# A change to a kernel

A Trainium2 kernel in Tile. Each change is traced through the code before it is run; then its result is given, and at the end why.

## The inputs

From the reference program:

~~~python
D_MODEL = 1024
BATCH = 1
SEQ = 512
DEPTH = 1
HEAD_DIM = 64
N_HEADS = D_MODEL // HEAD_DIM
DIL_HEADS = N_HEADS // 2
SB_HEADS = N_HEADS - DIL_HEADS
DIL_WIDTH = DIL_HEADS * HEAD_DIM
SB_WIDTH = SB_HEADS * HEAD_DIM
QKV_WIDTH = 3 * DIL_WIDTH + 3 * SB_WIDTH
DILATED_BRANCHES = ((128, 1), (512, 4), (2048, 16))
ROPE_DIM = HEAD_DIM // 4
ROPE_THETA = 500000.0
Q_BLOCK = 128
PEER_HEADS = 8
N_SUBKEYS = 128
N_EXPERTS = N_SUBKEYS * N_SUBKEYS
PEER_KEY_DIM = 256
PEER_TOPK = 16
TOKEN_BLOCK = 128
LN_EPS = 1e-5
DEEPNORM_ALPHA = (2.0 * DEPTH) ** 0.25
DEEPNORM_BETA = (8.0 * DEPTH) ** -0.25
kernel_name = "hybrid_dilated_stickbreak_peer_deepnorm"
_drawn_inputs = setup_inputs
def setup_inputs(seed: int = 0) -> dict:
    key = jax.random.key(seed)
    ks = jax.random.split(key, 12)
    f32 = jnp.float32
    x = jax.random.normal(ks[0], (BATCH, SEQ, D_MODEL), f32)
    col_scale = jnp.concatenate([
        jnp.ones((2 * DIL_WIDTH,), f32), jnp.full((DIL_WIDTH,), DEEPNORM_BETA, f32),
        jnp.ones((2 * SB_WIDTH,), f32), jnp.full((SB_WIDTH,), DEEPNORM_BETA, f32)])
    w_in = jax.random.normal(ks[1], (DEPTH, D_MODEL, QKV_WIDTH), f32) * (D_MODEL ** -0.5) * col_scale
    w_out = jax.random.normal(ks[2], (DEPTH, D_MODEL, D_MODEL), f32) * (D_MODEL ** -0.5) * DEEPNORM_BETA
    ln1_g = 1.0 + 0.02 * jax.random.normal(ks[3], (DEPTH, D_MODEL), f32)
    ln1_b = 0.02 * jax.random.normal(ks[4], (DEPTH, D_MODEL), f32)
    peer_wq = jax.random.normal(ks[5], (DEPTH, D_MODEL, PEER_HEADS * PEER_KEY_DIM), f32) * (D_MODEL ** -0.5)
    peer_sub_keys = jax.random.normal(ks[6], (DEPTH, PEER_HEADS, 2, N_SUBKEYS, PEER_KEY_DIM // 2), f32) \
        * ((PEER_KEY_DIM // 2) ** -0.5)
    peer_u = jax.random.normal(ks[7], (DEPTH, N_EXPERTS, D_MODEL), f32) * (D_MODEL ** -0.5)
    peer_v = jax.random.normal(ks[8], (DEPTH, N_EXPERTS, D_MODEL), f32) * DEEPNORM_BETA * (PEER_HEADS ** -0.5)
    ln2_g = 1.0 + 0.02 * jax.random.normal(ks[9], (DEPTH, D_MODEL), f32)
    ln2_b = 0.02 * jax.random.normal(ks[10], (DEPTH, D_MODEL), f32)
    return {"x": x, "w_in": w_in, "w_out": w_out, "ln1_g": ln1_g, "ln1_b": ln1_b,
            "peer_wq": peer_wq, "peer_sub_keys": peer_sub_keys, "peer_u": peer_u,
            "peer_v": peer_v, "ln2_g": ln2_g, "ln2_b": ln2_b}
def setup_inputs(seed=0):
    import zlib
    import numpy as np
    out = dict(_drawn_inputs(seed))
    spreads = {}
    factors = {}
    for name, (base, spread) in spreads.items():
        noise = np.random.default_rng([zlib.crc32(name.encode()), seed]).standard_normal(out[name].shape)
        drawn = base * np.exp(spread * noise) if base else spread * noise
        out[name] = __import__('jax').numpy.asarray(drawn.astype(out[name].dtype))
    for name, factor in factors.items():
        out[name] = (out[name] * factor).astype(out[name].dtype)
    return out
~~~

## The kernel

This version passes the check below. Parts that the changes do not touch are left out, as marked.

~~~python
from contextlib import ExitStack
from itertools import cycle
import numpy as np
import concourse.bass as bass
import concourse.tile as tile
from concourse import mybir
from concourse._compat import with_exitstack
F32 = mybir.dt.float32
F32R = mybir.dt.float32r
BF16 = mybir.dt.bfloat16
I32 = mybir.dt.int32
U32 = mybir.dt.uint32
AF = mybir.ActivationFunctionType
OP = mybir.AluOpType
AX = mybir.AxisListType
PSUM = bass.MemoryType.PSUM
P = 128
S = 512
D = 1024
KD = D // P
NT = S // P
HD = 64
NH = 8
PH = 8
TOPK = 16
NSEL = PH * TOPK
ALPHA = float(np.float32(2.0 ** 0.25))
EPS = 1e-5
NEG = -1.0e30
FMIN = -3.0e38
CUTS = [16, 8, 5, 4, 3, 2, 2, 2] + [1] * 8
OFFS = [sum(CUTS[:i]) for i in range(16)]
NCAND = sum(CUTS)
# ... lines 34 to 46 left out
        with np.errstate(divide="ignore"):
# ... lines 48 to 50 left out
    tri = np.where(t >= s, -1.0, 0.0).astype(np.float32)
# ... lines 52 to 58 left out
PARTS = (0,), (1, 2, 3)
SPAN = slice(0, P), slice(P, S)
ND = S - 2 * P
GRP = 16
NG32 = ND // GRP
CG = 8
TG = 4
LEAD = 30
KT = 6
MIXB = (6, 4, 4)
PRE0 = 72
QGATH = 3
QH = 2
PRE1 = 7
GSTEP = 24
GBUF = 3
GB1, GB2, GB3 = 5, 4, 2
NG = 4 * P
GEND = P - 8
WBUF = 4
GST = 64
MAGIC = 12582912.0
PRE = 2 * P - 8
@with_exitstack
def build(ctx, nc, tc, a):
    def open_pool(stack, name, side, bufs=1, space=None):
        kw = {"space": space} if space is not None else {}
        return stack.enter_context(tc.tile_pool(name=name, bufs=bufs, side=side, **kw))
# ... lines 87 to 101 left out
    work = open_pool(qs, "work", "left", 2)
    qws = ExitStack()
    qw = open_pool(qws, "qw", "left")
    def high(pool, src, shape, nm, bufs=2):
        hi = pool.tile(shape, F32R, name=nm + "h", bufs=bufs)
        lo = pool.tile(shape, F32R, name=nm + "l", bufs=bufs)
        nc.scalar.activation(hi, src, AF.Copy)
        return hi, lo
    def low(src, parts):
        nc.vector.tensor_sub(parts[1], src, parts[0].bitcast(F32))
    def mm3(ps, ah, al, bh, bl, first, last, **kw):
        nc.tensor.matmul(ps, ah, bh, start=first, stop=False, **kw)
        nc.tensor.matmul(ps, ah, bl, start=False, stop=False, **kw)
        nc.tensor.matmul(ps, al, bh, start=False, stop=last, **kw)
    def wload(src, shape):
        w = wst.tile(shape, F32, name="w", bufs=WBUF)
        nc.sync.dma_start(w, src)
        parts = high(wsp, w, shape, "w")
        low(w, parts)
        return parts
    mm_banks = cycle(("m0", "m1", "m2"))
    def bank(nm):
        if nm == "mm":
            nm = next(mm_banks)
        return (ps_h if nm == "h" else ps_f).tile([P, 512], F32, name=nm, bufs=2 if nm == "h" else 1)
    def half_stats(r, st, i):
        nc.vector.bn_stats(st[:, i], r[:, i * 512:(i + 1) * 512])
    def stats_tile():
        return keep.tile([P, 2, 6], F32, name="st", bufs=4)
    def stats(st):
        s_ = stats_steps(st)
        next(s_)
        return next(s_)
    def stats_steps(st):
        mv = keep.tile([P, 2], F32, name="mv", bufs=2)
        nc.vector.bn_aggr(mv, st.rearrange("p a b -> p (a b)"))
        w = keep.tile([P, 4], F32, name="lw", bufs=2)
        nc.vector.tensor_scalar_add(w[:, 0:1], mv[:, 1:2], EPS)
        nc.scalar.activation(w[:, 1:2], w[:, 0:1], AF.Ln)
        nc.scalar.activation(w[:, 2:3], w[:, 1:2], AF.Exp, scale=-0.5)
        yield mv
        nc.vector.tensor_mul(w[:, 3:4], w[:, 2:3], w[:, 2:3])
        nc.vector.tensor_mul(w[:, 3:4], w[:, 3:4], w[:, 0:1])
        nc.vector.tensor_scalar(w[:, 3:4], w[:, 3:4], -0.5, 1.5, op0=OP.mult, op1=OP.add)
        nc.vector.tensor_mul(w[:, 2:3], w[:, 2:3], w[:, 3:4])
        yield mv, w[:, 2:3]
    def transpose4(src, nm="tr"):
        tr = bank(nm).rearrange("p (j t) -> p j t", j=4)
        for j in range(4):
            nc.tensor.transpose(tr[:, j], src[:, j * P:(j + 1) * P], ident)
        return tr
    nc.scalar.preload_act_table_set("natural_log_exp_and_others")
    ones = const.tile([P, 1], F32, name="ones")
    nc.vector.memset(ones, 1.0)
    x2 = keep.tile([P, NT, D], F32, name="x2")
    gate0 = keep.tile([P, NSEL], F32, name="gate0")
    eidx = [[keep.tile([P, NSEL // 2], I32, name=f"eidx{t}{e}") for e in range(2)] for t in range(2)]
    hg = keep.tile([P, NSEL], F32, name="hg")
    gate1 = keep.tile([P, NSEL], F32, name="gate1")
    hg1 = keep.tile([P, NSEL], F32, name="hg1")
    gd = tc.dram_tile([P, P // CG - 1, NG32 - 1, CG, GRP], F32, name="gd")
    xh = xsp.tile([P, KD, S - P], F32R, name="x2h")
    xl = xsp.tile([P, KD, S - P], F32R, name="x2l")
    x0f = xsp.tile([P, KD, P], F32, name="x0f")
    o0f = xsp.tile([P, KD, P], F32, name="o0f")
    kA = qkv.tile([P, 4, S], F32, name="kA")
    kB = qkv.tile([P, 4, S], F32, name="kB")
    qA, qB = {}, {}
    v = qkv.tile([P, NT, D], F32, name="v")
    ident = const.tile([P, P], F32, name="c_ident")
    cs = qw.tile([P, NT, 32], F32, name="c_cs")
    small = const.tile([P, 48 + P], F32, name="c_small")
    iota = small[:, 48:]
    smallb = const.tile([P, 48], BF16, name="smallb")
    def xs(tb, k):
        sl = slice((tb - 1) * P, tb * P)
        return xh[:, k, sl], xl[:, k, sl]
    def split_x(k, t):
        nc.scalar.activation(xh[:, k], t, AF.Copy)
        nc.vector.tensor_sub(xl[:, k], t, xh[:, k].bitcast(F32))
    def rotary(q, tb):
        c_ = cs[:, tb, None, :]
        t1 = qw.tile([P, NH, 16], F32, name="t1")
        t2 = qw.tile([P, NH, 16], F32, name="t2")
        nc.vector.tensor_mul(t1, q[:, :, 0:16], c_[:, :, 0:16].to_broadcast([P, NH, 16]))
        nc.vector.tensor_mul(t2[:, :, 0:8], q[:, :, 8:16], c_[:, :, 16:24].to_broadcast([P, NH, 8]))
        nc.vector.tensor_mul(t2[:, :, 8:16], q[:, :, 0:8], c_[:, :, 24:32].to_broadcast([P, NH, 8]))
        nc.vector.tensor_add(q[:, :, 0:16], t1, t2)
    def turn(q, dst):
        tr = bank("tr").rearrange("p (j t) -> p j t", j=4)
        for j in range(4):
            nc.tensor.transpose(tr[:, j], q[:, 2 * j:2 * j + 2].rearrange("p h d -> p (h d)"), ident)
        nc.scalar.activation(dst, tr, AF.Copy)
    GROUPS = ("rot", kA, 1.0), ("tok", 0, 1.0), ("rot", qA, -0.125), ("t", kB, 1.0), ("tok", 512, 1.0), ("t", qB, 0.125)
    def target(g, pair):
        dst = GROUPS[g][1]
        if isinstance(dst, dict):
            dst[pair] = qkv.tile([P, 4, len(PARTS[pair]) * P], F32, name=f"q{'AB'[dst is qB]}{pair}")
            return dst[pair]
        return dst if isinstance(dst, int) else dst[:, :, SPAN[pair]]
    def place_tok(tb, kind, dst, scale, ps):
        if kind == "tok":
            nc.scalar.activation(v[:, tb, dst:dst + 512], ps, AF.Copy)
            return
        q = qw.tile([P, NH, HD], F32, name="q", bufs=2)
        nc.scalar.activation(q.rearrange("p h d -> p (h d)"), ps, AF.Copy, scale=scale)
        if kind == "rot":
            rotary(q, tb)
        turn(q, dst)
    def project_block0():
        for g, (kind, _, scale) in enumerate(GROUPS):
            dst = target(g, 0)
            ps = bank("mm")
            wd, kn = (256, 4) if kind == "t" else (512, 2)
            for i in range(4):
                ch, kq = (i // 2, i % 2) if kind == "t" else (0, i)
                w = wst.tile([P, kn, wd], F32, name="w", bufs=WBUF)
                src = a["w_in"][g, i].rearrange("p (k c) -> p k c", k=kn)
                if g == i == 0:
                    for k in range(2):
                        (nc.scalar, nc.sync)[k].dma_start(w[:, k], src[:, k])
                        (nc.sync, nc.scalar)[k].dma_start(x0f[:, 2 * k:2 * k + 2], a["xT"][:, 2 * k:2 * k + 2, :P])
                    nc.scalar.dma_start(x0f[:, 4:], a["xT"][:, 4:, :P])
                else:
                    nc.sync.dma_start(w, src)
                for k in range(kn):
                    kk = kn * kq + k
                    nc.tensor.matmul(ps[:, ch * wd:(ch + 1) * wd], x0f[:, kk], w[:, k], start=kk == 0, stop=kk == KD - 1)
                yield
            if g == 0:
                for t, n_ in ((ident, "c_ident"), (cs, "c_cs"), (small, "c_small")):
                    nc.gpsimd.dma_start(t, a[n_])
            place_tok(0, kind, dst, scale, ps)
    def project_in():
        tbs = PARTS[1]
        n = len(tbs)
        for g, (kind, _, scale) in enumerate(GROUPS):
            dst = target(g, 1)
            pst = None if kind == "t" else [bank("mm") for _ in range(n)]
            wd, kn = (256, 4) if kind == "t" else (512, 2)
            for i in range(4):
                ch, kq = (i // 2, i % 2) if kind == "t" else (0, i)
                if g == 0:
                    for k in range(2):
                        t = qw.tile([P, 3 * P], F32, name="xt", bufs=2)
                        nc.sync.dma_start(t, a["xT"][:, 2 * kq + k, P:])
                        split_x(2 * kq + k, t)
                wh, wl = wload(a["w_in"][g, i].rearrange("p (k c) -> p k c", k=kn), [P, kn, wd])
                if kind == "t" and kq == 0:
                    pst = [bank("mm") for _ in range(2)]
                for k in range(kn):
                    kk = kn * kq + k
                    if kind == "t":
                        for j in range(2):
                            sl = slice(j * P, (j + 1) * P)
                            mm3(pst[j][:, :n * P], wh[:, k, sl], wl[:, k, sl], xh[:, kk], xl[:, kk], kk == 0, kk == KD - 1)
                    else:
                        for t in range(n):
                            mm3(pst[t], *xs(tbs[t], kk), wh[:, k], wl[:, k], kk == 0, kk == KD - 1)
                    if k < kn - 1:
                        yield
                if kind == "t" and kq == 1:
                    for j in range(2):
                        nc.scalar.activation(dst[:, 2 * ch + j], pst[j][:, :n * P], AF.Copy, scale=scale)
                yield
            if kind != "t":
                for t in range(n):
                    place_tok(tbs[t], kind, dst if kind == "tok" else dst[:, :, t * P:(t + 1) * P], scale, pst[t])
    def group(tb):
        st = {"po": bank("h")}
        for n_ in ("nm", "z", "rz"):
            st[n_] = work.tile([P, NH], F32, name=n_, bufs=3)
        return st
    def head_a(tb, h, st, tag):
        n = (tb + 1) * P
        rows = slice((h % 2) * 64, (h % 2) * 64 + 64)
        ps = bank(tag)
        nc.tensor.matmul(ps[:, :n], qA[tb > 0][rows, h // 2, max(tb - 1, 0) * P:max(tb, 1) * P], kA[rows, h // 2, :n], start=True, stop=True)
        yield
        s_ = work.tile([P, 512], F32, name="su", bufs=5)
        nc.vector.tensor_tensor_reduce(s_[:, :n], ps[:, :n], maska[:, (3 - tb) * P:], 1.0, 3.0e38,
                                       op0=OP.add, op1=OP.min, accum_out=st["nm"][:, h:h + 1])
        yield
        nc.scalar.activation(s_[:, :n], s_[:, :n], AF.Exp, bias=st["nm"][:, h:h + 1], scale=-1.0, accum_out=st["z"][:, h:h + 1])
        yield
        tr = ps.rearrange("p (b t) -> p b t", b=4)
        for kb in range(tb + 1):
            nc.tensor.transpose(tr[:, kb], s_[:, kb * P:(kb + 1) * P], ident)
        yield
        pT = s_.rearrange("p (b t) -> p b t", b=4)
        nc.scalar.activation(pT[:, :tb + 1], tr[:, :tb + 1], AF.Copy)
        yield
        for kb in range(tb + 1):
            nc.tensor.matmul(st["po"][:, h * HD:(h + 1) * HD], pT[:, kb], v[:, kb, h * HD:(h + 1) * HD], start=kb == 0, stop=kb == tb)
        yield
    def head_b(tb, h, st, tag):
        n = (tb + 1) * P
        rows = slice((h % 2) * 64, (h % 2) * 64 + 64)
        ps = bank(tag).rearrange("p (b t) -> p b t", b=4)
        for kb in range(tb + 1):
            nc.tensor.matmul(ps[:, kb], kB[rows, h // 2, kb * P:(kb + 1) * P], qB[tb > 0][rows, h // 2, max(tb - 1, 0) * P:max(tb, 1) * P],
                             start=kb == 0, stop=False, skip_group_check=True)
        nc.tensor.matmul(ps[:, tb], identb, maskb, start=False, stop=True, skip_group_check=True)
        yield
        zf = ps.rearrange("p b t -> p (b t)")[:, :n]
        u = work.tile([P, 512], F32, name="su", bufs=5)
        nc.scalar.activation(u[:, :n], zf, AF.Abs)
        nc.scalar.activation(u[:, :n], u[:, :n], AF.Exp, scale=-1.0)
        nc.scalar.activation(u[:, :n], u[:, :n], AF.Ln, bias=ones)
        yield
        nc.vector.scalar_tensor_tensor(u[:, :n], zf, 0.0, u[:, :n], op0=OP.max, op1=OP.add)
        yield
        nc.tensor.matmul(zf, tri, u[:, :n], start=False, stop=tb == 0, skip_group_check=True)
        for j in range(1, tb + 1):
            nc.tensor.matmul(zf[:, :n - j * P], mones, u[:, j * P:n], start=False, stop=j == tb, skip_group_check=True)
        yield
        nc.scalar.activation(u[:, :n], zf, AF.Exp)
        yield
        at = u.rearrange("p (b t) -> p b t", b=4)
        for kb in range(tb + 1):
            nc.tensor.matmul(st["po"][:, h * HD:(h + 1) * HD], at[:, kb], v[:, kb, 512 + h * HD:512 + (h + 1) * HD], start=kb == 0, stop=kb == tb)
        yield
    def close_a(st):
        o = work.tile([P, 512], F32, name="o", bufs=3)
        nc.vector.reciprocal(st["rz"], st["z"])
        nc.vector.tensor_mul(o.rearrange("p (h d) -> p h d", h=NH), st["po"].rearrange("p (h d) -> p h d", h=NH), st["rz"][:, :, None].to_broadcast([P, NH, HD]))
        return o
    def close_b(st):
        o = work.tile([P, 512], F32, name="o", bufs=3)
        nc.scalar.activation(o, st["po"], AF.Copy)
        return o
    def heads(tb, done, one, close, k0):
        st = group(tb)
        for h in range(NH):
            for _ in one(tb, h, st, next(tags)):
                pass
            yield
        done.append((close(st), tb, k0))
    def heads_a(tb, done):
        return heads(tb, done, head_a, close_a, 0)
    def heads_b(tb, done):
        return heads(tb, done, head_b, close_b, 4)
    def xcol(tb, ks):
        return x1[:, ks] if tb == 1 else xf[:, ks, (tb - 2) * P:(tb - 1) * P]
    def place(done):
        for o, tb, k0 in done:
            tr = transpose4(o)
            if tb:
                nc.scalar.activation(xcol(tb, slice(k0, k0 + 4)), tr, AF.Copy)
                continue
            nc.scalar.activation(o0f[:, k0:k0 + 4], tr, AF.Copy)
        done.clear()
    def epilogue(kind, tb, st):
        o = (close_a if kind == "a" else close_b)(st)
        yield
        place([(o, tb, 0 if kind == "a" else 4)])
        yield
    def attend_a(tb):
        done = []
        yield from heads_a(tb, done)
        place(done)
    def attend_b(tb):
        done = []
        yield from heads_b(tb, done)
        place(done)
    def x0(ks):
        return x0f[:, ks]
    def until(main, side, ratio):
        n = 0
        for _ in main:
            n += 1
            while n >= ratio:
                n -= ratio
                next(side, None)
    def chain(*steps):
        for s_ in steps:
            yield from s_
    def run(*steps):
        ratio = steps[-1] if isinstance(steps[-1], tuple) else (1,) * len(steps)
        for _ in mix(*steps[:len(ratio)], ratio):
            pass
    def mix(*steps):
        ratio = steps[-1]
        live = [(s_, r) for s_, r in zip(steps, ratio)]
        while live:
            for s_, r in list(live):
                for _ in range(r):
                    if next(s_, s_) is s_:
                        live.remove((s_, r))
                        break
                    yield
    def head(steps, n):
        for _ in range(n):
            if next(steps, steps) is steps:
                return
            yield
    sts = {}
    top, topi = {}, {}
    def add_out(tb, c, ps):
        sl = slice(c * 512, (c + 1) * 512)
        nc.vector.scalar_tensor_tensor(x2[:, tb, sl], x2[:, tb, sl], ALPHA, ps, op0=OP.mult, op1=OP.add)
        if c == 0:
            sts[tb] = stats_tile()
        half_stats(x2[:, tb], sts[tb], c)
    def wraw(src, shape):
        w = wst.tile(shape, F32, name="w", bufs=WBUF)
        nc.sync.dma_start(w, src)
        return w
    def project_first():
        for c in range(2):
            ps = bank("h")
            for kq in range(4):
                w = wraw(a["w_out"][c, kq], [P, 2, 512])
                for k in range(2):
                    kk = 2 * kq + k
                    nc.tensor.matmul(ps, o0f[:, kk], w[:, k], start=kk == 0, stop=kk == KD - 1)
                yield
            add_out(0, c, ps)
    wo, ln1 = {}, []
    def load_out():
        for c in range(2):
            for kq in range(4):
                wo[c, kq] = wop.tile([P, 2, 512], F32, name=f"wo{c}{kq}")
                nc.scalar.dma_start(wo[c, kq], a["w_out"][c, kq])
                yield
        for n in ("ln1_g", "ln1_b"):
            ln1.append(wop.tile([P, D], F32, name=n))
            nc.scalar.dma_start(ln1[-1], a[n].to_broadcast([P, D]))
            yield
    def project_out(tb):
        for c in range(2):
            ps = bank(("m2", "tr")[c])
            for kq in range(4):
                for k in range(2):
                    kk = 2 * kq + k
                    nc.tensor.matmul(ps, xcol(tb, kk), wo[c, kq][:, k], start=kk == 0, stop=kk == KD - 1)
                yield
            if c == 0:
                yield
            add_out(tb, c, ps)
    def normalize(tb):
        t = [] if tb == 0 else ln1
        if tb == 0:
            for n in ("ln1_g", "ln1_b"):
                t.append(wst.tile([P, D], F32, name="w", bufs=WBUF))
                nc.sync.dma_start(t[-1], a[n].to_broadcast([P, D]))
        r = x2[:, tb]
        s_ = stats_steps(sts[tb])
        mv = next(s_)
        halves = [slice(g * 512, (g + 1) * 512) for g in range(2)]
        for sl in halves:
            nc.vector.scalar_tensor_tensor(r[:, sl], r[:, sl], mv[:, 0:1], t[0][:, sl], op0=OP.subtract, op1=OP.mult)
        if tb:
            yield
        mv, rs = next(s_)
        for sl in halves:
            nc.vector.scalar_tensor_tensor(r[:, sl], r[:, sl], rs, t[1][:, sl], op0=OP.mult, op1=OP.add)
        yield
        for g in range(2):
            tr = transpose4(r[:, g * 512:(g + 1) * 512], "a" if g and tb == 0 else "tr")
            ks = slice(4 * g, 4 * g + 4)
            if tb:
                nc.scalar.activation(xcol(tb, ks), tr, AF.Copy)
            else:
                nc.scalar.activation(x0(ks), tr, AF.Copy)
        yield
    def topk16(tb, i, sc):
        for _ in topk_ops(tb, i, sc):
            pass
    def topk_ops(tb, i, sc):
        s2 = rq.tile([P, P], F32, name="s2", bufs=3)
        nc.vector.max(top[tb][:, i, 0:8], sc)
        yield
        nc.vector.max_index(topi[tb][:, i, 0:8], top[tb][:, i, 0:8], sc)
        yield
        nc.vector.match_replace(s2, top[tb][:, i, 0:8], sc, FMIN)
        yield
        nc.vector.max(top[tb][:, i, 8:16], s2)
        yield
        nc.vector.max_index(topi[tb][:, i, 8:16], top[tb][:, i, 8:16], s2)
        yield
    def keys(c):
        skT = rq.tile([P, 2, P], F32, name="skT", bufs=2)
        nc.sync.dma_start(skT, a["skT"][:, 2 * c:2 * c + 2])
        return skT
    def tops(tbs):
        for tb in tbs:
            p = r1 if tb == 1 else rp
            top[tb] = p.tile([P, 16, 16], F32, name=f"top{tb}")
            topi[tb] = p.tile([P, 16, 16], U32, name=f"topi{tb}")
    def query_first():
        tops((0,))
        ws = [wraw(a["peer_wq"][:, 0, kh], [P, 4, 256]) for kh in range(2)]
        for c in range(8):
            skT = keys(c)
            sc = rq.tile([P, 3, P], F32, name="sc", bufs=2)
            for j in range(2):
                sl = slice(j * P, (j + 1) * P)
                ps = bank("h")[:, :P]
                for kk in range(KD):
                    nc.tensor.matmul(ps, ws[kk // 4][:, kk % 4, sl], x0(kk), start=kk == 0, stop=kk == KD - 1)
                qT = rq.tile([P, 3 * P], F32, name="qT", bufs=2)[:, :P]
                nc.scalar.activation(qT, ps, AF.Copy)
                psc = bank("ab"[j])[:, :P]
                nc.tensor.matmul(psc, qT, skT[:, j], start=True, stop=True)
                nc.scalar.activation(sc[:, j], psc, AF.Copy)
            if c < 7:
                ws = [wraw(a["peer_wq"][:, c + 1, kh], [P, 4, 256]) for kh in range(2)]
            for j in range(2):
                topk16(0, 2 * c + j, sc[:, j])
            yield
    wqt, skt, qps, qts, scs = {}, {}, {}, {}, {}
    def load_q(c):
        if c < 8:
            for kh in range(2):
                wqt[c, kh] = wq.tile([P, 4, 256], F32, name="wq", bufs=4)
                nc.sync.dma_start(wqt[c, kh], a["peer_wq"][:, c, kh])
            skt[c] = keys(c)
    def q_mm(it, tbs):
        c, j = it // 2, it % 2
        fresh = it not in qps
        if fresh:
            qps[it] = bank("ab"[j])[:, :3 * P]
        for kk in range(KD):
            w = wqt[c, kk // 4][:, kk % 4, j * P:(j + 1) * P]
            rows = [(slice(P, 3 * P), xf[:, kk])] if 2 in tbs else []
            if 1 in tbs:
                rows.append((slice(0, P), x1[:, kk]))
            for n, (sl, x_) in enumerate(rows):
                nc.tensor.matmul(qps[it][:, sl], w, x_, start=fresh and kk == n == 0, stop=kk == KD - 1, skip_group_check=True)
    def q_copy(it):
        qts[it] = rq.tile([P, 3 * P], F32, name="qT", bufs=2)
        nc.scalar.activation(qts[it], qps.pop(it), AF.Copy)
    def q_scores(it):
        qT, skT = qts.pop(it), skt[it // 2]
        psc = bank(("m0", "m1")[it % 2])[:, :3 * P]
        for t in range(3):
            sl = slice(t * P, (t + 1) * P)
            nc.tensor.matmul(psc[:, sl], qT[:, sl], skT[:, it % 2], start=True, stop=True)
        scs[it] = rq.tile([P, 3, P], F32, name="sc", bufs=3)
        nc.scalar.activation(scs[it].rearrange("p t n -> p (t n)"), psc, AF.Copy)
    def route_steps(tb, h0=0, n=PH):
        hs = slice(h0, h0 + n)
        ks = slice(h0 * 16, (h0 + n) * 16)
        NK = n * 16
        def rt(shape, nm, dt=F32):
            return rq.tile(shape, dt, name=nm, bufs=1)
# ... lines 549 to 561 left out
        def best_ops(h):
            c2 = rq.tile([P, NCAND], F32, name="c2", bufs=2)
            nc.vector.max(best[:, h, 0:8], cand[:, h])
            yield
            nc.vector.max_index(posu[:, h, 0:8], best[:, h, 0:8], cand[:, h])
            yield
            nc.vector.match_replace(c2, best[:, h, 0:8], cand[:, h], FMIN)
            yield
            nc.vector.max(best[:, h, 8:16], c2)
            yield
            nc.vector.max_index(posu[:, h, 8:16], best[:, h, 8:16], c2)
            yield
# ... lines 574 to 595 left out
        HS = H2 * 16
        big = [P, H2, 16, 16]
        for e in range(n // H2):
# ... lines 599 to 602 left out
            ge = (rq if tb else wst).tile([P, HS, 16], F32, name="w", bufs=1 if tb else WBUF)
# ... lines 604 to 610 left out
        nc.vector.reduce_sum(gz, gt_, axis=AX.X)
# ... lines 612 to 634 left out
        tr = bank("tr").rearrange("p (j t) -> p j t", j=4)
        for j, s_ in enumerate((i1, i2, gt_.rearrange("p h k -> p (h k)"))):
            nc.tensor.transpose(tr[:, j], s_, ident)
        s1 = rp.tile([P, P], BF16, name="s1", bufs=2)
        sg = rp.tile([P, 2, P], F32, name="sg", bufs=2)
# ... lines 640 to 642 left out
        yield
    def load_x2():
        for tb in range(NT):
            nc.sync.dma_start(x2[:, tb], a["x"][tb * P:(tb + 1) * P])
            yield
# ... lines 648 to 651 left out
    def gather(n):
        tb, kind, j = n // (2 * P), n // P % 2, n % P
        if n < PRE0:
            pool, nm, more = g3, "g3", GB3
        else:
            pool, nm, more = (g2[0], "g2", GB2) if g2 else (None, None, 0)
        if n % (GB1 + more) < GB1:
            pool, nm, more = gat, "g", GB1
        u = pool.tile([P, D], F32, name=nm, bufs=more)
        nc.gpsimd.indirect_dma_start(out=u, out_offset=None, in_=a["peer_v" if kind else "peer_u"],
                                     in_offset=bass.IndirectOffsetOnAxis(ap=eidx[tb][j // 64][:, j % 64:j % 64 + 1], axis=0))
        return u
    def gather_use(n, u):
        tb, kind, j = n // (2 * P), n // P % 2, n % P
        gate_, hs = sets[tb]
# ... lines 667 to 682 left out
    done = issued = 0
    limit = 0
    def gathers(n):
        nonlocal done, issued
        while done < n:
            ahead_ = GB1 + (GB2 if g2 else GB3 if issued < PRE0 else 0)
            while issued < min(done + ahead_ - 1, limit):
                gus[issued] = gather(issued)
                issued += 1
            gather_use(done, gus.pop(done))
            done += 1
            yield
    pb = project_block0()
    run(head(pb, 12))
    def wcl(name, shape):
        t = work.tile(shape, F32, name=name, bufs=1)
        nc.gpsimd.dma_start(t, a[name])
        return t
    maska = wcl("c_maska", [P, NT * P])
    tri = wcl("c_tri", [P, P])
    maskbf = work.tile([P, 512], F32, name="su", bufs=5)[:, :P]
    nc.gpsimd.dma_start(maskbf, a["c_maskb"])
    identb = work.tile([P, P], BF16, name="identb", bufs=1)
    nc.vector.tensor_copy(identb, ident)
    nc.vector.tensor_copy(smallb, small[:, :48])
    maskb = work.tile([P, P], BF16, name="maskb", bufs=1)
    nc.vector.tensor_copy(maskb, maskbf)
    mones = work.tile([P, P], F32, name="mones", bufs=1)
    nc.vector.memset(mones, -1.0)
    us, usp, gls, vs, vsp, acts, gts, gate = {}, {}, {}, {}, {}, {}, {}, {}
    steps = [(tb, t) for tb in (2, 3) for t in range(0, P, TG)]
    NS = len(steps)
    hot1, hot, hot2, gps, stages = {}, {}, {}, {}, {}
    def one_hot_b(s):
        if s < NS:
            tb, t = steps[s]
            hot1[s] = gb.tile([P, P, TG], BF16, name="o1b", bufs=GBUF)
            nc.vector.tensor_tensor(hot1[s], gate[tb][0][:, None, t:t + TG].to_broadcast([P, P, TG]), iob, op=OP.is_equal)
    def one_hot_2(s):
        if s < NS:
            tb, t = steps[s]
            hot2[s] = gb.tile([P, TG, P], F32, name="o2")
            nc.vector.tensor_tensor(hot2[s], gate[tb][1][:, 0, t:t + TG, None].to_broadcast([P, TG, P]),
                                    iota[:, None, :].to_broadcast([P, TG, P]), op=OP.is_equal)
    def gated(s):
        if s < NS:
            tb, t = steps[s]
            o1b = hot1.pop(s)
            hot[s] = gb.tile([P, TG, P], F32, name="o1", bufs=GBUF)
            for j in range(TG):
                nc.scalar.activation(hot[s][:, j], o1b[:, :, j], AF.Copy, scale=gate[tb][1][:, 1, t + j:t + j + 1])
    def g_mm(s):
        o1, o2 = hot.pop(s), hot2.pop(s)
        gps[s] = bank(("a", "b", "mm", "mm", "mm")[s % 5])
        for j in range(TG):
            nc.tensor.matmul(gps[s][:, j * P:(j + 1) * P], o2[:, j], o1[:, j], start=True, stop=True)
    def g_out(s):
        gi, t0 = s * TG // GRP, s * TG % GRP
        if t0 == 0:
            stages[0] = stg.tile([P, P, GRP], F32, name="stage") if gi < NG32 - 1 else glast
        nc.scalar.activation(stages[0][:, :, t0:t0 + TG], gps.pop(s).rearrange("p (j i) -> p i j", j=TG), AF.Copy)
        if t0 + TG == GRP and gi < NG32 - 1:
            for i, e in ((CG, GST), (GST, P)):
                nc.sync.dma_start(gd[:, i // CG - 1:e // CG - 1, gi], stages[0][:, i:e].rearrange("p (g c) t -> p g c t", c=CG))
            nc.scalar.activation(gts[0][:, gi], stages[0][:, :CG], AF.Copy)
    def load_u(c):
        if c < P:
            us[c] = wst.tile([P, KD, P], F32, name="w", bufs=WBUF)
            nc.sync.dma_start(us[c], a["uT"][c])
    def gelu(c, ps):
        if c % 2 == 0:
            gls[c // 2] = up.tile([P, 2, ND], F32, name="gl", bufs=LEAD // 2 + 2)
        nc.scalar.activation(gls[c // 2][:, c % 2], ps[:, :ND], AF.Gelu)
    hps = {}
    def h_part(c, k0, k1):
        if k0 == 0:
            hps[c] = ps_h.tile([P, 512], F32, name="h", bufs=2)
        for k in range(k0, k1):
            nc.tensor.matmul(hps[c][:, :ND], us[c][:, k], xf[:, k], start=k == 0, stop=k == KD - 1)
        if k1 == KD:
            del us[c]
    def h_mm(c):
        if c < P:
            h_part(c, 0, KD)
            gelu(c, hps.pop(c))
    ahead = iter([(c, k) for c in range(LEAD) for k in range(KD)])
    def run_ahead(n):
        out = None
        for _ in range(n):
            nxt_ = next(ahead, None)
            if nxt_ is None:
                break
            c, k = nxt_
            if k == 0:
                load_u(c + 3)
                if c and c - 1 in hps:
                    out = c - 1
            h_part(c, k, k + 1)
        if out is not None:
            gelu(out, hps.pop(out))
    tags = cycle("ab")
    proj = project_in()
    run(pb, attend_a(0), load_x2(), (3, 2, 1))
    tags = cycle(("a", "b", "mm", "mm", "mm"))
    run(attend_b(0))
    run(project_first())
    tags = cycle("ab")
    norm = normalize(0)
    next(norm)
    run(head(proj, 3))
    run(norm)
    first = query_first()
    run(head(first, 4))
    run(first, route_steps(0, 0, 4), (1, 6))
    rest = []
    limit = PRE0 + GB1 - 1
    early = gathers(PRE0)
    until(mix(route_steps(0, 4, 4), head(early, PRE1), (2, 1)), proj, 1)
    run(head(early, 12), head(proj, 8), (3, 2))
    run(early, proj, chain(*(heads_a(tb, rest) for tb in PARTS[1])), MIXB)
    qws.close()
    rqs.close()
    xf = open_pool(ctx, "xfp", "right").tile([P, KD, 2 * P], F32, name="xf")
    g2.append(open_pool(ctx, "g2", "right"))
    yg.append(g2[0].tile([P, D], F32, name="yg"))
# ... lines 808 to 810 left out
    x1 = open_pool(wqs, "x1p", "right").tile([P, KD, P], F32, name="x1")
# ... lines 812 to 814 left out
    gs = gathers(NG)
    place(rest)
    def load_g(c):
        if c < P and c % CG == 0:
            gts[c // CG] = gtp.tile([P, NG32 - 1, CG, GRP], F32, name="gt")
            if c:
                nc.sync.dma_start(gts[c // CG], gd[:, c // CG - 1])
    def load_v(c):
        if c >= P:
            return
        vs[c] = vq.tile([P, D], F32, name="v", bufs=3)
        nc.sync.dma_start(vs[c], a["peer_v"][c * P:(c + 1) * P])
    with tc.manual_schedule():
        def take(n):
            for _ in head(gs, n):
                pass
        tasks = [("b", tb, h) for tb in (3, 2, 1) for h in range(NH)]
        NTASK = len(tasks)
        live, sts_, after = {}, {}, []
        fill = iter(())
        lo_ = load_out()
        for i in range(-1, NTASK + 2):
            def go(j):
                if 0 <= j < NTASK:
                    next(live[j])
            next(lo_, None)
            new = i + 1 < NTASK
            if new:
                kind, tb, h = tasks[i + 1]
                if h == 0:
                    sts_[tb] = group(tb)
                live[i + 1] = head_b(tb, h, sts_[tb], ("a", "b", "m0", "m1")[(i + 1) % 4])
                go(i + 1)
            go(i)
            for g_ in list(after):
                if next(g_, g_) is g_:
                    after.remove(g_)
            if new:
                go(i + 1)
            next(fill, None)
            go(i - 1)
            go(i - 1)
            take(3 if 10 <= i < 18 else 2)
            next(fill, None)
# ... lines 859 to 871 left out
        for _ in fill:
# ... lines 873 to 880 left out
        for _ in project_out(1):
            take(1)
        norm = normalize(1)
# ... lines 884 to 912 left out
        glast = open_pool(ctx, "gls", "left").tile([P, P, GRP], F32, name="glast")
# ... lines 914 to 917 left out
        iob = gb.tile([P, P, TG], BF16, name="iob", bufs=1)
        nc.vector.tensor_copy(iob, iota[:, :, None].to_broadcast([P, P, TG]))
        load_g(0)
        for i, _ in enumerate(route_steps(2)):
# ... lines 922 to 932 left out
        third, late = route_steps(3), route_steps(1)
# ... lines 934 to 952 left out
        def split_v(c, part=3):
            if c < P:
                if part & 1:
                    k = c % 3 if c >= P - 9 else 0
                    if k:
                        pool, nm, n = ((gat, "g", GB1), (g2[0], "g2", GB2))[k - 1]
                        vsp[c] = [pool.tile([P, D], F32R, name=nm, bufs=n) for _ in range(2)]
                    else:
                        vsp[c] = [vp.tile([P, D], F32R, name="v" + s_, bufs=3) for s_ in "hl"]
                    nc.scalar.activation(vsp[c][0], vs[c], AF.Copy)
                if part & 2:
                    low(vs.pop(c), vsp[c])
# ... lines 965 to 978 left out
        yps = [[ps_y.tile([P, 512], F32, name=f"y{t}{h}") for h in range(2)] for t in range(2)]
        def act_prep(c, n, part=3):
            if part & 1:
# ... lines 982 to 985 left out
                if c >= P - 12:
                    ah, al = (up.tile([P, 2, ND], F32R, name="gl", bufs=LEAD // 2 + 2) for _ in range(2))
                else:
                    hl = vp.tile([P, 2, 2 * ND], F32R, name="a", bufs=2)
# ... lines 990 to 997 left out
        def y_mm(t, c, halves=(0, 1)):
            ah, al = (x_[:, t * P:(t + 1) * P] for x_ in acts[c])
            vh, vl = vsp[c]
            terms = (ah, vh), (ah, vl), (al, vh)
            for n, (s_, w_) in enumerate(terms):
                for hf in halves:
                    nc.tensor.matmul(yps[t][hf], s_, w_[:, hf * 512:(hf + 1) * 512],
                                     start=c == 0 and n == 0, stop=c == P - 1 and n == len(terms) - 1)
        def final(tb):
# ... lines 1007 to 1013 left out
            else:
                y = wst.tile([P, D], F32, name="w", bufs=WBUF)
# ... lines 1016 to 1029 left out
        def spent(b, e):
            return 0.16 * (e - b) + 0.84 * max(0, min(e, P - LEAD) - b)
        pre = done
        nxt = {"v": 1, "a": 2, "l": 3}
        def upto(kind, last, use):
            now = list(range(nxt[kind], min(last, P - 1) + 1))
            nxt[kind] += len(now)
            for c in now:
                use(c)
            return now
        def upto_a(last):
            now = []
            while nxt["a"] <= min(last, P - 1):
                c = nxt["a"]
                n = 2
                nxt["a"] += n
                act_prep(c, n, 1)
                now.append((c, n))
            return now
        def split_all(c):
            ext = max(0, c - (P - 11))
            nv = upto("v", min(c + 5, c + 1 + (c > P - LEAD) + ext), lambda k: split_v(k, 1))
            na = upto_a(c + 1 + max(0, ext - 1))
            for k in nv:
                split_v(k, 2)
            for k in na:
                act_prep(*k, 2)
        for c in range(P - KT):
            split_all(c)
            goal = min(NG, pre - (-(NG - pre) * spent(0, c) // spent(0, GEND)))
            if done < goal:
                for _ in gathers(int(goal)):
                    pass
                if done == NG:
                    todo2 = chain(todo2, final(1))
            next(todo2, None)
            h_mm(c + LEAD)
            for t in range(2):
# ... lines 1068 to 1071 left out
            if c == P - LEAD:
# ... lines 1073 to 1075 left out
                for n in ("ln2_g", "ln2_b"):
                    ln2.append(wst.tile([P, D], F32, name="w", bufs=WBUF))
                    nc.sync.dma_start(ln2[-1], a[n].to_broadcast([P, D]))
        upto("l", P, load_v)
        for c in range(P - KT, P):
            split_all(c)
        run(todo2)
        for t in range(2):
            for hfs in ((0, 1),) if t == 0 else ((0,), (1,)):
                for c in range(P - KT, P):
                    y_mm(t, c, hfs)
            run(final(t + 2))
def by_tile(w, g):
    if g in (3, 4):
        return w.reshape(2, 4, P, 2, 256).transpose(3, 0, 2, 1, 4).reshape(4, P, 1024)
    return w.reshape(4, 2, P, 512).transpose(0, 2, 1, 3).reshape(4, P, 1024)
def layout(inputs):
    f = {k: np.asarray(v) for k, v in inputs.items()}
    x = f["x"].reshape(S, D)
    arr = {
        "x": x,
        "xT": x.T.reshape(KD, P, S).transpose(1, 0, 2),
        "w_in": np.stack([by_tile(f["w_in"].reshape(D, 6, 512)[:, g], g) for g in (1, 2, 0, 4, 5, 3)]),
        "w_out": f["w_out"].reshape(4, 2, P, 2, 512).transpose(3, 0, 2, 1, 4),
        "peer_wq": f["peer_wq"].reshape(2, 4, P, 8, 256).transpose(2, 3, 0, 1, 4),
        "skT": f["peer_sub_keys"].reshape(16, P, P).transpose(2, 0, 1),
        "peer_u": f["peer_u"].reshape(P * P, D),
        "peer_v": f["peer_v"].reshape(P * P, D),
        "uT": f["peer_u"].reshape(P, P, KD, P).transpose(0, 3, 2, 1),
    }
    for n in ("ln1_g", "ln1_b", "ln2_g", "ln2_b"):
        arr[n] = f[n].reshape(1, D)
    arr.update(make_consts())
    return {k: np.ascontiguousarray(v) for k, v in arr.items()}
def kernel(**inputs):
    import concourse.bacc as bacc
    from concourse.bass_utils import run_bass_kernel_spmd
    nc = bacc.Bacc("TRN2", target_bir_lowering=False, num_devices=1)
    arrays = layout(inputs)
    aps = {n: nc.dram_tensor(n, v.shape, mybir.dt.from_np(v.dtype), kind="ExternalInput").ap() for n, v in arrays.items()}
    aps["out"] = nc.dram_tensor("out", (S, D), F32, kind="ExternalOutput").ap()
    with tile.TileContext(nc) as tc:
        build(nc, tc, aps)
    r = run_bass_kernel_spmd(nc, [arrays], core_ids=[0])
    return r.results[0]["out"].reshape(1, S, D)
~~~

## The check

Each version is built for the chip and then run in the instruction-level simulator with its race detector on. The run must end, and the outputs must be finite and agree with the reference within bounds. A version can fail by a data race, a semaphore race, a deadlock, NaN or inf, wrong values, a read of memory that it has not written, or a refusal by the build. The simulator fills memory that was never written with NaN and refuses most reads of bytes that still belong to an earlier tile. Tile gives a tile its slot at its first write; tiles of one tag take their slots in the order in which the code first writes them, while other ready work may be reordered; a deadlock over slots is found when the kernel is built.

## Change 1, to the kernel above

~~~diff
--- before.py
+++ after.py
@@ -192,23 +192,27 @@
         for j in range(4):
             nc.tensor.transpose(tr[:, j], q[:, 2 * j:2 * j + 2].rearrange("p h d -> p (h d)"), ident)
         nc.scalar.activation(dst, tr, AF.Copy)
-    GROUPS = ("rot", kA, 1.0), ("tok", 0, 1.0), ("rot", qA, -0.125), ("t", kB, 1.0), ("tok", 512, 1.0), ("t", qB, 0.125)
+    GROUPS = ("rot", kA, 1.0), ("tok", 0, 1.0), ("rot", qA, -0.125), ("t", kB, 1.0), ("t", qB, 0.125), ("tok", 512, 1.0)
     def target(g, pair):
         dst = GROUPS[g][1]
         if isinstance(dst, dict):
             dst[pair] = qkv.tile([P, 4, len(PARTS[pair]) * P], F32, name=f"q{'AB'[dst is qB]}{pair}")
             return dst[pair]
         return dst if isinstance(dst, int) else dst[:, :, SPAN[pair]]
+    def scaled(tb, kind, scale, ps):
+        q = qw.tile([P, NH, HD], F32, name="q", bufs=2)
+        nc.scalar.activation(q.rearrange("p h d -> p (h d)"), ps, AF.Copy, scale=scale)
+        if kind == "rot":
+            rotary(q, tb)
+        return q
     def place_tok(tb, kind, dst, scale, ps):
         if kind == "tok":
             nc.scalar.activation(v[:, tb, dst:dst + 512], ps, AF.Copy)
             return
-        q = qw.tile([P, NH, HD], F32, name="q", bufs=2)
-        nc.scalar.activation(q.rearrange("p h d -> p (h d)"), ps, AF.Copy, scale=scale)
-        if kind == "rot":
-            rotary(q, tb)
-        turn(q, dst)
+        turn(scaled(tb, kind, scale, ps), dst)
     def project_block0():
+        late = {}
+        n = 0
         for g, (kind, _, scale) in enumerate(GROUPS):
             dst = target(g, 0)
             ps = bank("mm")
@@ -220,18 +224,24 @@
                 if g == i == 0:
                     for k in range(2):
                         (nc.scalar, nc.sync)[k].dma_start(w[:, k], src[:, k])
-                        (nc.sync, nc.scalar)[k].dma_start(x0f[:, 2 * k:2 * k + 2], a["xT"][:, 2 * k:2 * k + 2, :P])
-                    nc.scalar.dma_start(x0f[:, 4:], a["xT"][:, 4:, :P])
+                        (nc.sync, nc.scalar)[k].dma_start(x0f[:, 2 * k:2 * k + 2], a["x0T"][:, 2 * k:2 * k + 2])
+                    nc.sync.dma_start(x0f[:, 4:], a["x0T"][:, 4:])
                 else:
                     nc.sync.dma_start(w, src)
                 for k in range(kn):
                     kk = kn * kq + k
                     nc.tensor.matmul(ps[:, ch * wd:(ch + 1) * wd], x0f[:, kk], w[:, k], start=kk == 0, stop=kk == KD - 1)
+                n += 1
+                if n in late:
+                    turn(*late.pop(n))
                 yield
             if g == 0:
                 for t, n_ in ((ident, "c_ident"), (cs, "c_cs"), (small, "c_small")):
                     nc.gpsimd.dma_start(t, a[n_])
-            place_tok(0, kind, dst, scale, ps)
+            if kind == "tok":
+                place_tok(0, kind, dst, scale, ps)
+            else:
+                late[n + (2 if kind == "rot" else 1)] = scaled(0, kind, scale, ps), dst
     def project_in():
         tbs = PARTS[1]
         n = len(tbs)
@@ -247,6 +257,8 @@
                         nc.sync.dma_start(t, a["xT"][:, 2 * kq + k, P:])
                         split_x(2 * kq + k, t)
                 wh, wl = wload(a["w_in"][g, i].rearrange("p (k c) -> p k c", k=kn), [P, kn, wd])
+                if g == i == 0:
+                    yield
                 if kind == "t" and kq == 0:
                     pst = [bank("mm") for _ in range(2)]
                 for k in range(kn):
@@ -356,14 +368,59 @@
         yield
         place([(o, tb, 0 if kind == "a" else 4)])
         yield
-    def attend_a(tb):
-        done = []
-        yield from heads_a(tb, done)
-        place(done)
-    def attend_b(tb):
-        done = []
-        yield from heads_b(tb, done)
-        place(done)
+    def four_a(g, st, tag):
+        ps = bank(tag).rearrange("p (i t) -> p i t", i=4)
+        hs = slice(4 * g, 4 * g + 4)
+        for i in range(4):
+            rows = slice(i % 2 * 64, i % 2 * 64 + 64)
+            nc.tensor.matmul(ps[:, i], qA[0][rows, 2 * g + i // 2], kA[rows, 2 * g + i // 2, :P], start=True, stop=True)
+        yield
+        u, w = (work.tile([P, 512], F32, name="su", bufs=5).rearrange("p (i t) -> p i t", i=4) for _ in range(2))
+        nc.vector.tensor_add(u, ps, maska[:, None, 3 * P:].to_broadcast([P, 4, P]))
+        nc.vector.tensor_reduce(st["nm"][:, hs], u, axis=AX.X, op=OP.min)
+        nc.vector.tensor_sub(u, u, st["nm"][:, hs, None].to_broadcast([P, 4, P]))
+        nc.scalar.activation(u, u, AF.Exp, scale=-1.0)
+        nc.vector.reduce_sum(st["z"][:, hs], u, axis=AX.X)
+        yield
+        for i in range(4):
+            nc.tensor.transpose(ps[:, i], u[:, i], ident)
+        yield
+        nc.scalar.activation(w, ps, AF.Copy)
+        yield
+        for i in range(4):
+            h = 4 * g + i
+            nc.tensor.matmul(st["po"][:, h * HD:(h + 1) * HD], w[:, i], v[:, 0, h * HD:(h + 1) * HD], start=True, stop=True)
+        yield
+    def four_b(g, st, tag):
+        zf = bank(tag)
+        ps = zf.rearrange("p (i t) -> p i t", i=4)
+        for i in range(4):
+            rows = slice(i % 2 * 64, i % 2 * 64 + 64)
+            nc.tensor.matmul(ps[:, i], kB[rows, 2 * g + i // 2, :P], qB[0][rows, 2 * g + i // 2], start=i == 0, stop=False, skip_group_check=True)
+        for i in range(4):
+            nc.tensor.matmul(ps[:, i], identb, maskb, start=False, stop=False, skip_group_check=True)
+        yield
+        u = work.tile([P, 512], F32, name="su", bufs=5)
+        nc.scalar.activation(u, zf, AF.Abs)
+        nc.scalar.activation(u, u, AF.Exp, scale=-1.0)
+        nc.scalar.activation(u, u, AF.Ln, bias=ones)
+        nc.vector.scalar_tensor_tensor(u, zf, 0.0, u, op0=OP.max, op1=OP.add)
+        yield
+        nc.tensor.matmul(zf, tri, u, start=False, stop=True, skip_group_check=True)
+        nc.scalar.activation(u, zf, AF.Exp)
+        yield
+        for i in range(4):
+            h = 4 * g + i
+            nc.tensor.matmul(st["po"][:, h * HD:(h + 1) * HD], u[:, i * P:(i + 1) * P], v[:, 0, 512 + h * HD:512 + (h + 1) * HD], start=True, stop=True)
+        yield
+        o = work.tile([P, 512], F32, name="o", bufs=3)
+        nc.scalar.activation(o[:, :256], st["po"][:, 256 * g:256 * g + 256], AF.Copy)
+        yield
+        tr = bank("tr").rearrange("p (j t) -> p j t", j=4)
+        for j in range(2):
+            nc.tensor.transpose(tr[:, j], o[:, j * P:(j + 1) * P], ident)
+        nc.scalar.activation(o0f[:, 4 + 2 * g:6 + 2 * g], tr[:, :2], AF.Copy)
+        yield
     def x0(ks):
         return x0f[:, ks]
     def until(main, side, ratio):
@@ -407,16 +464,18 @@
         w = wst.tile(shape, F32, name="w", bufs=WBUF)
         nc.sync.dma_start(w, src)
         return w
-    def project_first():
+    def first_out(kq):
         for c in range(2):
-            ps = bank("h")
-            for kq in range(4):
-                w = wraw(a["w_out"][c, kq], [P, 2, 512])
-                for k in range(2):
-                    kk = 2 * kq + k
-                    nc.tensor.matmul(ps, o0f[:, kk], w[:, k], start=kk == 0, stop=kk == KD - 1)
-                yield
-            add_out(0, c, ps)
+            if c not in psf:
+                psf[c] = bank(("h", "mm")[c])
+            w = wraw(a["w_out"][c, kq], [P, 2, 512])
+            for k in range(2):
+                kk = 2 * kq + k
+                nc.tensor.matmul(psf[c], o0f[:, kk], w[:, k], start=kk == 0, stop=kk == KD - 1)
+            if kq == 3:
+                add_out(0, c, psf[c])
+            yield
+    psf = {}
     wo, ln1 = {}, []
     def load_out():
         for c in range(2):
@@ -780,17 +839,60 @@
             h_part(c, k, k + 1)
         if out is not None:
             gelu(out, hps.pop(out))
+    proj = project_in()
+    xload = load_x2()
+    with tc.manual_schedule():
+        def go(steps, n=1):
+            run(head(steps, n))
+        st = group(0)
+        a0, a1 = (four_a(g, st, "ab"[g]) for g in range(2))
+        go(pb, 2)
+        go(a0)
+        go(a1)
+        go(a0)
+        go(a1)
+        go(pb, 2)
+        go(a0)
+        go(pb)
+        go(a0)
+        go(a1)
+        go(pb)
+        go(a0)
+        go(a1)
+        go(pb)
+        go(a1)
+        go(pb)
+        place([(close_a(st), 0, 0)])
+        go(xload)
+        go(pb, 2)
+        st = group(0)
+        b0, b1 = (four_b(g, st, "ab"[g]) for g in range(2))
+        go(b0)
+        go(b1)
+        go(b0)
+        go(b1)
+        run(pb)
+        pf = chain(*(first_out(kq) for kq in range(4)))
+        go(b0)
+        go(pf)
+        go(b1)
+        go(pf)
+        go(b0)
+        go(pf)
+        go(b0)
+        go(b1)
+        go(b1)
+        next(proj)
+        go(pf)
+        go(b0)
+        go(b1)
+        run(pf)
+        norm = normalize(0)
+        next(norm)
+        go(proj, 2)
+        run(norm)
+    run(xload)
     tags = cycle("ab")
-    proj = project_in()
-    run(pb, attend_a(0), load_x2(), (3, 2, 1))
-    tags = cycle(("a", "b", "mm", "mm", "mm"))
-    run(attend_b(0))
-    run(project_first())
-    tags = cycle("ab")
-    norm = normalize(0)
-    next(norm)
-    run(head(proj, 3))
-    run(norm)
     first = query_first()
     run(head(first, 4))
     run(first, route_steps(0, 0, 4), (1, 6))
@@ -1095,7 +1197,8 @@
     arr = {
         "x": x,
         "xT": x.T.reshape(KD, P, S).transpose(1, 0, 2),
-        "w_in": np.stack([by_tile(f["w_in"].reshape(D, 6, 512)[:, g], g) for g in (1, 2, 0, 4, 5, 3)]),
+        "x0T": x[:P].T.reshape(KD, P, P).transpose(1, 0, 2),
+        "w_in": np.stack([by_tile(f["w_in"].reshape(D, 6, 512)[:, g], g) for g in (1, 2, 0, 4, 3, 5)]),
         "w_out": f["w_out"].reshape(4, 2, P, 2, 512).transpose(3, 0, 2, 1, 4),
         "peer_wq": f["peer_wq"].reshape(2, 4, P, 8, 256).transpose(2, 3, 0, 1, 4),
         "skT": f["peer_sub_keys"].reshape(16, P, P).transpose(2, 0, 1),
~~~

### Trace

1. The hunks, in order.
- `GROUPS`: qB becomes g=4, the second v half g=5. `scaled` is split out of `place_tok` (tag "q", bufs=2).
- `project_block0`: `x0f` is loaded from the new `x0T`; `turn` is deferred through `late` (bank "tr").
- `project_in`: one extra `yield` after the first `wload`.
- `attend_a/b` are replaced by `four_a`, `four_b`: banks "a", "b", "tr", `st["po"]` (tag "h"), tags "su", "o", `o0f`.
- `project_first` becomes `first_out`: `psf[0]` on "h", `psf[1]` on "mm".
- New `tc.manual_schedule()` driver; `run(xload)` after it.
- `layout`: `x0T` added, `w_in` order (1, 2, 0, 4, 3, 5).

2. Does the weight order match `GROUPS`? Position 4 holds column group 3 (qB, kind "t"); position 5 holds group 5 ("tok", 512). `by_tile` uses the narrow layout for `g in (3, 4)`, which are the two "t" groups. `x0T` is [P, KD, P], equal to `xT[:, :, :P]`. Consistent.

3. `late`, run by hand. Each group has 4 yields; `scaled` runs on the resume after n = 4(g+1).
- g0 (rot): `late[6]`, kA.
- g2 (rot): `late[14]`, qA.
- g3 (t): `late[17]`, kB.
- g4 (t): `late[21]`, qB.
- g5 is "tok", placed at the end by `run(pb)`.

All keys are at most 24, so none is left over. The "q" tiles 1 to 4 are read at 6, 14, 17, 21, each before the tile two later is written (13 and 17 for tiles 2 and 3, 21 for tile 4). Two slots suffice. `cs` and `ident` are loaded before the first `scaled`.

4. Reads against writes in the driver. `run(head(pb, 12))` leaves n=12, and `go(pb, 2)` gives n=14, so qA[0] is written before `go(a0)`. v[:, 0, 0:512] was placed at step 9. Then n runs 16, 17, 18, 19, 20, and `go(pb, 2)` gives 22, so kB (17) and qB[0] (21) precede `go(b0)`. `run(pb)` writes v[:, 0, 512:] before the fourth b step reads it. a0 and a1 each get five `go` calls for five stages, so `close_a` finds all eight heads of `po` and `z` written.

5. b stages against `pf`. b0 gets six calls and b1 six, for six stages. The first four `go(pf)` cover kq=0,1, reading `o0f[:, 0:4]`, written by `place`. `o0f[:, 4:8]` is written by the last `go(b0)`, `go(b1)` before `run(pf)` reaches kq=2. `add_out(0, ...)` reads `x2[:, 0]`, loaded by `go(xload)`; blocks 1 to 3 follow in `run(xload)`, long before their use. `next(proj)` writes `xh`, `xl` and one "w" tile, each read at once.

6. Slots. "su" (5): `maskbf` is released after its copy; a0 and a1 take four tiles; b0 and b1 take two more after the a tiles are read out. "h" (2): po_a, po_b, then `psf[0]` takes po_a's slot, released by `close_a` earlier in the code. "mm" cycle: groups 0 to 5 use m0, m1, m2, m0, m1, m2; `psf[1]` takes m0, last read by `scaled` for g3. `go(proj, 2)` resumes and takes m1, m2, m0 after `run(pf)` and `add_out` have read `psf[1]`. "o" (3): three tiles. No cycle over slots arises from the printed lines.

7. Written-bits. In `four_b`, only i=0 has `start=True`; it clears the bank's bits on all four quadrants, and i=1..3 overwrite disjoint columns and set them. The mask matmuls and the `tri` matmul then accumulate. `tri` acts on the partition axis, so one N=512 matmul serves four heads, within one bank. The `po` matmuls are single `start=True` writes; clearing bits keeps data, and nothing accumulates there later. `psf[0]` and `psf[1]` are separate live tiles, in separate banks. The arithmetic of `four_a` matches `head_a`: exp(-(s - min)), with qA scaled by -0.125. `tensor_add` has one PSUM input, which is legal.

8. The new score matmuls and their neighbours on TensorE. In `four_a`:
`rows = slice(i % 2 * 64, i % 2 * 64 + 64)`
`nc.tensor.matmul(ps[:, i], qA[0][rows, ...], kA[rows, ...], start=True, stop=True)`
- i=0: operands at partitions 0-63, output columns 0-127 of bank "a".
- i=1: partitions 64-127, columns 128-255, same bank.
- i=2: partitions 0-63, columns 256-383.
- i=3: partitions 64-127, columns 384-511.

M=128, so every write covers all four quadrants. The Trainium skill, "TensorE: Matmul & The Clock Gate", states that the row tile follows the operands' start partition, and that matmuls in distinct row groups run concurrently, starting a few nanoseconds apart. So i=0 and i=1 are different row tiles writing one bank back to back.

9. Does anything separate them? The loop has no `yield`, wait or other instruction between i=0 and i=1, and i=1 reads nothing i=0 writes. Tile gives two TensorE instructions queue order only. Program order of start and end does not prevent overlap. The Trainium skill, "PSUM — Partial Sum Buffer", states that different row tiles cannot access one bank at the same time, that software must synchronise them, and that two such writes into one bank and quadrant raise a collision error. The removed path avoided this: each head called `bank(tag)` with `next(tags)`, so each row tile had its own PSUM tile, and all K=64 matmuls into it used one `rows`. That separation goes with `attend_a`. The suspicion does not close.

10. `four_b` repeats the pattern: kB and qB rows alternate 0-63 and 64-127 into `zf`, one bank, four matmuls in a row. `skip_group_check=True` concerns accumulation groups and adds no wait.

11. Remaining places. `st["po"]` is read by ScalarE for g=0 while TensorE writes g=1's columns; Tile serialises same-bank pairs of two engines within a tensor. Moving the `x0f[:, 4:]` load to `nc.sync` keeps its tracked dependency. The extra `yield` in `project_in` shifts the interleave by one step; `proj` is still exhausted by `run(early, proj, ...)`. Pool definitions and `make_consts` are left out and are not relied on.

12. Weighing. Data flow, slots and accumulation bits close in steps 2 to 7. The fault left is the unordered pair of TensorE writes from row tiles 0 and 64 into bank "a", met at the first `go(a0)`, on every schedule, since the manual order puts them next to each other; `four_b` comes second. A refusal at build is possible, but no printed line shows one. The forecast is a PSUM bank conflict, reported as a data race.

Verdict before the run: it fails with a data race (chance of passing: 17 in 100).

### Result

The version failed with a data race.

~~~text
PsumBankConflict: PSUM bank conflict (core 0): PE WRITE(a_243) and the earlier PE WRITE(a_243) both use PSUM bank 6, partitions 0-31, and nothing orders them: the earlier instruction is PE instruction #41 and engine PE is only synchronized with PE instructions through #40. PSUM collision: two Tensor Engine matmuls from different row tiles (stationary operands at SBUF partitions 0 and 64, tiling mode 64x128) write the same PSUM bank quadrant (partitions 0-127 and 0-127) without ordering. The PE array runs different row tiles of one tiling mode concurrently; on trn2 this is NRT error 1004 (PSUM_COLLISION) at 4 or more fp32 columns per matmul and silently wrong sums at 1-2 columns.
Prior Instruction I-244 :  PE Matmult wait:S[Activation_49]>=5 out=[dt.float32@a_243_set:[[512, 128], [1, 128]]] in=[dt.float32@kA_116_set:[[2048, 64], [1, 128]], dt.float32@qA0_179_set:[[512, 64], [1, 128]]] start_tensor_calc=True stop_tensor_calc=True tile_size=(64, 128) tile_position=(0, 0) 
Current Instruction I-245 :  PE Matmult out=[dt.float32@a_243_set+128:[[512, 128], [1, 128]]] in=[dt.float32@kA_116_set+131072:[[2048, 64], [1, 128]], dt.float32@qA0_179_set+32768:[[512, 64], [1, 128]]] start_tensor_calc=True stop_tensor_calc=True tile_size=(64, 128) tile_position=(64, 0) 
~~~

## Trying a fix

Steps 8 and 9 found this: I-244 and I-245 are heads 0 and 1 in `a_243`, bank 6, at row tiles 0 and 64. Step 10's `four_b` matches. Each bank needs one row tile: group heads by parity, and delay `b0`'s output copy past `b1`'s `po` writes.

~~~diff
--- before.py
+++ after.py
@@ -372,7 +372,7 @@
         ps = bank(tag).rearrange("p (i t) -> p i t", i=4)
         hs = slice(4 * g, 4 * g + 4)
+        rows = slice(g * 64, g * 64 + 64)
         for i in range(4):
-            rows = slice(i % 2 * 64, i % 2 * 64 + 64)
-            nc.tensor.matmul(ps[:, i], qA[0][rows, 2 * g + i // 2], kA[rows, 2 * g + i // 2, :P], start=True, stop=True)
+            nc.tensor.matmul(ps[:, i], qA[0][rows, i], kA[rows, i, :P], start=True, stop=True)
         yield
         u, w = (work.tile([P, 512], F32, name="su", bufs=5).rearrange("p (i t) -> p i t", i=4) for _ in range(2))
@@ -381,5 +381,5 @@
         nc.vector.tensor_sub(u, u, st["nm"][:, hs, None].to_broadcast([P, 4, P]))
         nc.scalar.activation(u, u, AF.Exp, scale=-1.0)
-        nc.vector.reduce_sum(st["z"][:, hs], u, axis=AX.X)
+        nc.vector.reduce_sum(st["z"].rearrange("p (i e) -> p e i", e=2)[:, g], u, axis=AX.X)
         yield
         for i in range(4):
@@ -389,5 +389,5 @@
         yield
         for i in range(4):
-            h = 4 * g + i
+            h = 2 * i + g
             nc.tensor.matmul(st["po"][:, h * HD:(h + 1) * HD], w[:, i], v[:, 0, h * HD:(h + 1) * HD], start=True, stop=True)
         yield
@@ -395,7 +395,7 @@
         zf = bank(tag)
         ps = zf.rearrange("p (i t) -> p i t", i=4)
+        rows = slice(g * 64, g * 64 + 64)
         for i in range(4):
-            rows = slice(i % 2 * 64, i % 2 * 64 + 64)
-            nc.tensor.matmul(ps[:, i], kB[rows, 2 * g + i // 2, :P], qB[0][rows, 2 * g + i // 2], start=i == 0, stop=False, skip_group_check=True)
+            nc.tensor.matmul(ps[:, i], kB[rows, i, :P], qB[0][rows, i], start=i == 0, stop=False, skip_group_check=True)
         for i in range(4):
             nc.tensor.matmul(ps[:, i], identb, maskb, start=False, stop=False, skip_group_check=True)
@@ -411,5 +411,5 @@
         yield
         for i in range(4):
-            h = 4 * g + i
+            h = 2 * i + g
             nc.tensor.matmul(st["po"][:, h * HD:(h + 1) * HD], u[:, i * P:(i + 1) * P], v[:, 0, 512 + h * HD:512 + (h + 1) * HD], start=True, stop=True)
         yield
@@ -880,6 +880,6 @@
         go(b0)
         go(pf)
+        go(b1)
         go(b0)
-        go(b1)
         go(b1)
         next(proj)
~~~

Bank "a" now takes only row tile 0 and bank "b" only row tile 64, in both new functions, with no extra bank or tile. `close_a` still sees `z` in head order, through a column step of two. Both fourth stages of `four_b` precede the first copy of `po`, so no unwritten column is read. The risks are the strided reduction output and an ordering fault in the manual schedule that the first message hid; the count of stages is unchanged. Chance of passing: 80 in 100.

The patched version passed the check.

The pass confirms that no bank conflict remains and that the strided `z`, the regrouped heads and the new driver order build and agree; no hunk was tested alone, and it was not run on a chip. The patch cures both functions. `b0`'s output copy now follows `b1`'s `po` matmuls, because its 256 columns hold heads of both parities. The forecast's one row tile per bank holds for the score matmuls alone: in both banks the transposes, mask and `tri` matmuls use all 128 rows.

## Why change 1 failed

The rule is in the Trainium skill, "PSUM — Partial Sum Buffer": different row tiles must not write one bank and quadrant at once, and software must order them.

`head_a` and `head_b` also alternate `rows`, but each head takes its own `bank(tag)` tile, with one `rows` per tile.

By that page the fault is real on a chip: 128 columns per matmul is above the 4 from which error 1004 is raised (not run on a chip).

The trace in hindsight. Steps 8 and 9 decided it. Two statements are false. Step 6 has `psf[0]` take the slot of po_a after po_b; in the driver the first `go(pf)` writes `psf[0]` before the fourth `go(b0)` writes po_b, so the first writes run po_a, `psf[0]`, po_b, and two slots still suffice because `close_a` comes before both later tiles. Step 5 says `xh`, `xl` and the "w" tile are "each read at once"; `xl` is first read by `mm3` at `go(proj, 2)`. The counts hold on recount: `late` keys 6, 14, 17, 21; five calls per a group, six per b group. The first result settles step 12's doubt: the build did not refuse. That run stopped too early to test the second place in step 10 or most of the data flow of steps 4, 5 and 7. The patched version ran to the end with the same slots and deferred turns, and with the heads regrouped, so nothing that the patch left in place failed the check. `four_b` was patched before its own score matmuls were reached, so that second place rests on its identical pattern and not on a run.

To carry over. When several matmuls with K below 128 are packed into column ranges of one PSUM tile, list each one's operand start partition. Different row tiles of one tiling mode writing the same bank and quadrant need separate PSUM tiles or an explicit ordering, since queue order on TensorE does not keep them apart.
